# A change to a kernel

A Trainium2 kernel in Tile. Each change is traced through the code before it is run; then its result is given, and at the end why.

## The inputs

From the reference program:

~~~python
D_MODEL = 2048
BATCH = 1
SEQ = 256
DEPTH = 1
HEAD_DIM = 128
N_HEADS = 4
BRANCH_WIDTH = N_HEADS * HEAD_DIM
N_BRANCHES = 4
DIFF_DIM = HEAD_DIM // 2
IDX_HEADS = 16
IDX_DIM = 64
TOPK_MAX = 256
DILATED_CONFIGS = ((128, 1), (512, 4), (2048, 16))
N_BUCKETS = 32
MAX_DISTANCE = 2048
BLOCK_Q = 128
RMS_EPS = 1e-6
N_BIAS_HEADS = 3 * N_HEADS
QKV_COLS = 3 * BRANCH_WIDTH
IN_SIZES = (N_BRANCHES * BRANCH_WIDTH, N_BRANCHES * D_MODEL, QKV_COLS, IDX_HEADS * IDX_DIM,
            IDX_DIM, IDX_HEADS, QKV_COLS, N_HEADS, QKV_COLS, QKV_COLS)
IN_OFFSETS = tuple(int(o) for o in np.cumsum(IN_SIZES)[:-1])
N_IN = int(sum(IN_SIZES))
MIX_WIDTH = D_MODEL
GROUP_WIDTH = MIX_WIDTH // 4
N_HEADS_PER_MIXER = GROUP_WIDTH // HEAD_DIM
CHUNK = 128
SHORT_CONV = 3
CONFORMER_CONV = 31
POOL_WINDOWS = (2, 4, 8, 16)
POOL_GROUP = GROUP_WIDTH // len(POOL_WINDOWS)
D_FF = ((8 * D_MODEL // 3 + 255) // 256) * 256
PLE_DIM = 256
EPS = 1e-6
A_COLS = 2 * GROUP_WIDTH
def setup_inputs(seed=0):
    out = dict(first_inputs(seed))
    for name, value in second_inputs(seed + 1).items():
        if name != "x":
            out[name + "_2"] = value
    return out
def setup_inputs(seed=0):
    import zlib
    import numpy as np
    out = dict(_drawn_inputs(seed))
    spreads = {}
    factors = {'diff_lk1': 5.892,
     'diff_lq2': 6.225,
     'diff_subln_w': 3.534,
     'sgu_ln_g_2': 6.134,
     'sgu_ln_b_2': 33.152,
     'sgu_b_2': 4.474,
     'cf_conv_b_2': 5.005,
     'cf_ln_g_2': 3.726,
     'cf_ln_b_2': 8.0,
     'norm_ple_g_2': 34.9,
     'pool_scale_2': 3.158,
     'norm_ffn_g_2': 3.449}
    for name, (base, spread) in spreads.items():
        noise = np.random.default_rng([zlib.crc32(name.encode()), seed]).standard_normal(out[name].shape)
        drawn = base * np.exp(spread * noise) if base else spread * noise
        out[name] = jnp.asarray(drawn.astype(out[name].dtype))
    for name, factor in factors.items():
        out[name] = (out[name] * factor).astype(out[name].dtype)
    return out
~~~

## The kernel

This version passes the check below. Parts that the changes do not touch are left out, as marked.

~~~python
import math
from contextlib import ExitStack
import numpy as np
import concourse.bass as bass
import concourse.tile as tile
from concourse import mybir
F32 = mybir.dt.float32
F32R = mybir.dt.float32r
AF = mybir.ActivationFunctionType
ALU = mybir.AluOpType
AX = mybir.AxisListType
PSUM = bass.MemoryType.PSUM
DRAM = bass.MemoryType.DRAM
P = 128
T = 256
D = 2048
KD = D // P
NB = 4
BW = 512
FF = 5632
CH = 512
# ... lines 22 to 29 left out
NHL = 3
# ... lines 31 to 34 left out
def shape_constants():
# ... lines 36 to 47 left out
    mult = ((d <= 128).astype(int) + ((d % 4 == 0) & (d <= 512)) + ((d % 16 == 0) & (d <= 2048))) * (dist >= 0)
# ... lines 49 to 61 left out
    for g, w in enumerate(POOL_WINDOWS):
# ... lines 63 to 78 left out
NCOL = sum(n for _, n in COLS)
# ... lines 80 to 84 left out
def layouts(inputs):
    cols = np.concatenate([np.asarray(inputs[n]).reshape(-1, P) for n, _ in COLS]).T
# ... lines 87 to 104 left out
    def step(self):
        if not self.done:
            try:
                next(self.gen)
            except StopIteration:
                self.done = True
    def finish(self):
        while not self.done:
            self.step()
FFN_PLAN = dict(
# ... lines 115 to 120 stand in the diff
    order=("P1", "r0", "r1", "P5", "bl", "P6", "P3", "P7", "l0", "Q4", "l1", "P2", "br"),
    sums=(("b11", "b12", "r1", "after"), ("b12", "b22", "r1", "after"), ("b11", "b22", "bl", "before"), ("b11", "b21", "P3", "before")),
    ends=("P3", "l1"),
    late=("P2", "P5", "Q4", "bl"),
)
class Load:
    def __init__(self, src, nk, ncols):
        self.src, self.nk, self.ncols = src, nk, ncols
        self.v = None
    def flat(self):
        return self.v.rearrange("p k n -> p (k n)")
class Unit:
    def __init__(self, src, nk, ncols, fn, load=None):
        self.nk, self.ncols, self.fn = nk, ncols, fn
        self.load = load or Load(src, nk, ncols)
        self.loads = [] if src is None else [self.load]
# ... lines 137 to 139 left out
        self.before, self.after = [], []
        self.late = False
class Kernel:
# ... lines 143 to 147 left out
    def add(self, gen, slow=False, name=None):
        lane = self.slow if slow else self.fast
        t = Task(gen, lane)
        lane.append(t)
        if name is not None:
            self.named[name] = t
        return t
# ... lines 155 to 164 left out
    def need(self, name):
        t = self.named[name]
        while not t.done:
            f = t.lane[0]
            f.finish()
            t.lane.remove(f)
    def gemm(self, w, kts, lhs, evac, fresh=None, need=None, sizes=(4,), add=True, bank=None):
        groups, i = [], 0
        while i < len(kts):
            size = sizes[min(len(groups), len(sizes) - 1)]
            groups.append(kts[i : i + size])
            i += size
        st, units = {}, []
        for gi, g in enumerate(groups):
            r, o = divmod(g[0][0], 4)
            src = w[r][:, o * CH : (o + len(g)) * CH].rearrange("p (k n) -> p k n", n=CH)
            def fn(hi, lo, gi=gi, g=g):
                if gi == 0 and fresh is not None:
                    fresh()
                if need is not None:
                    self.need(need(gi))
                if gi == 0:
                    st["ps"] = [bank() if bank else self.mm() for _ in range(2)]
                    st["lhs"] = lhs()
                last = gi == len(groups) - 1
                for i, (_, lk) in enumerate(g):
                    for m in range(2):
                        self.product(st["ps"][m], st["lhs"], lk, m, hi[:, i, :], lo[:, i, :], gi == 0 and i == 0, last and i == len(g) - 1)
                if last:
                    evac(st["ps"])
            units.append(Unit(src, len(g), CH, fn))
        if add:
            self.units += units
        return units
    def product(self, ps, lhs, k, m, hi, lo, first, last):
        nc, (xh, xl), ts = self.nc, lhs, slice(m * P, m * P + P)
# ... lines 201 to 203 left out
    def plan_loads(self):
        items = self.units
        for i, u in enumerate(items):
            for x in u.loads:
                x.need, x.unit = i, u
            u.load.last = i
            for pair in u.before + u.after:
                for x in pair:
                    x.last = i
        windows = [(items.index(u) + NHL - 1, items.index(v)) for u, v in self.windows]
        free = [-1] * (NRAW + NWIDE)
        loads = [x for u in items for x in u.loads]
        for x in loads:
            x.slot = min(range(NRAW), key=lambda n: free[n])
            x.after = free[x.slot]
            for u, v in windows:
                if u < x.need and x.last < v:
                    n = min(range(NRAW, NRAW + NWIDE), key=lambda n: free[n])
                    if max(free[n], u) < x.after:
                        x.slot, x.after = n, max(free[n], u)
            assert x.after < x.need
            free[x.slot] = x.last
        return loads
    def run_units(self):
        nc, total = self.nc, len(self.units)
        loads, hl = self.plan_loads(), {}
        def fetch(j):
            while loads and loads[0].after <= j:
                x = loads.pop(0)
                pool = self.pw if x.slot < NRAW else self.pS
# ... lines 234 to 236 left out
                for n in x.unit.parts if x.unit.load is x else [x.nk]:
                    first = x.unit is self.units[0]
                    if x.unit.load is x and not first:
                        x.unit.beside(k, k + n)
                    nc.sync.dma_start(out=x.v[:, k : k + n, :], in_=x.src[:, k : k + n, :])
# ... lines 242 to 244 left out
        def plus(pairs):
            for x, y in pairs:
                nc.vector.tensor_tensor(out=x.flat(), in0=x.flat(), in1=y.flat(), op=ALU.add)
        fetch(-1)
        for j in range(total + NHL - 1):
            q = j - (NHL - 1)
            late = j < total and self.units[j].late
            if late:
                self.units[q].fn(*hl.pop(q))
            if j < total:
# ... lines 255 to 258 left out
                plus(u.before)
                vv = u.load.flat()
                k = 0
                for n in u.parts:
                    u.pre(k, k + n)
                    o = slice(k * u.ncols, (k + n) * u.ncols)
                    nc.scalar.copy(out=hi[:, o], in_=vv[:, o])
                    nc.vector.tensor_tensor(out=lo[:, o], in0=vv[:, o], in1=hi[:, o].bitcast(F32), op=ALU.subtract)
                    k += n
                plus(u.after)
                hl[j] = [x[:, :c].rearrange("p (k n) -> p k n", k=u.nk) for x in (hi, lo)]
            if q >= 0:
                if not late:
# ... lines 272 to 278 stand in the diff
        b11, b12, b21, b22 = (Load(src(w, r), 4, CH) for r in range(2) for w in (wl, wr))
        def product(key, x, hi, lo, first):
            xh, xl = x
            for k in range(4):
                for i, (x_, w_) in enumerate(((xh, lo), (xh, hi), (xl, hi))):
                    nc.tensor.matmul(
                        st[key], x_[:, k, :], w_[:, k, :], start=first and k + i == 0, stop=k == 3 and i == 2, skip_group_check=True
                    )
        def bank(key):
            st[key] = self.mm()
        def keep(key, src, scale):
            st[key] = self.pS.tile([P, CH], F32, tag="sn", name="sn", bufs=4)
            nc.scalar.activation(out=st[key], in_=st[src], func=AF.Copy, scale=scale)
# ... lines 292 to 297 stand in the diff
            nc.scalar.copy(out=st["b"], in_=st["a"])
        def p5(hi, lo):
            if need is not None:
                self.need(need)
            bank("c")
            product("c", forms()["F5"], hi, lo, True)
            keep("s5", "c", 1.0)
        def p6(hi, lo):
            product("b", forms()["F6"], hi, lo, False)
            keep("s2", "b", -1.0)
        def p7(hi, lo):
            product("b", forms()["F7"], hi, lo, False)
            bank("d")
            nc.scalar.activation(out=st["d"], in_=st["b"], func=AF.Copy, scale=-1.0)
        def left_done():
            st["left"] = st.get("left", 0) + 1
            if st["left"] == 4:
                evac_l((st["a"], st["b"]))
        def q4(hi, lo):
            product("b", block(1, 1), hi, lo, False)
            left_done()
        def p2(hi, lo):
            product("a", block(1, 0), hi, lo, False)
# ... lines 321 to 326 stand in the diff
                    then()
            return Unit(src(w, r), 4, CH, fn)
        form = lambda load, fn: Unit(None, 4, CH, fn, load)
        it = {
            "P1": form(b11, p1),
            "P5": form(b11, p5),
            "P3": form(b22, lambda hi, lo: product("c", forms()["F3"], hi, lo, False)),
            "P6": form(b11, p6),
            "P2": form(b21, p2),
            "P7": form(b12, p7),
            "l0": rest(wl, 2, "ab", left_done),
            "l1": rest(wl, 3, "ab", left_done),
            "Q4": form(b11, q4),
        }
        it["r0"], it["r1"] = rest(wr, 2, "cd"), rest(wr, 3, "cd")
        ends = [lambda: evac_r(0, st["c"], st["s2"]), lambda: evac_r(1, st["d"], st["s5"])]
        return it, ends, dict(b11=b11, b12=b12, b21=b21, b22=b22)
    def weave(self, pairs, plan, more=None):
        def then(u, f):
            fn = u.fn
            def both(hi, lo):
                fn(hi, lo)
# ... lines 349 to 355 stand in the diff
            own.update(old)
            seq = [own[k] for k in plan["order"]]
            for x, y, k, when in plan["sums"]:
                u = own[k]
                (u.before if when == "before" else u.after).append((ld[x], ld[y]))
            for key, x in ld.items():
                for u in seq:
                    if u.load is x or any(x in p for p in u.before + u.after):
                        if u.load is x:
                            u.loads.insert(0, x)
                        else:
                            u.loads.append(x)
                        break
            for k in plan["late"]:
                own[k].late = True
            for k, f in zip(plan["ends"], ends):
                then(own[k], f)
            self.units += seq
            old, ends = {k: it[k] for k in ("r0", "r1")}, after
        self.units += [old["r0"], old["r1"]]
        for f in ends:
            then(old["r1"], f)
    def forms_of(self, lhs, out):
        nc = self.nc
        hi, lo = lhs
        f = self.pS.tile([P, 4, 2, 4, P], F32R, tag="forms", name="forms")
        for n, key in enumerate(("F5", "F6", "F3", "F7")):
            out[key] = (f[:, n, 0], f[:, n, 1])
        for k in (0, 2):
            x = []
            for r in range(2):
                t = self.pS.tile([P, CH], F32, tag="sn", name="fx", bufs=4).rearrange("p (k t) -> p k t", k=2)
                ks = slice(4 * r + k, 4 * r + k + 2)
                nc.vector.tensor_tensor(out=t, in0=hi[:, ks, :].bitcast(F32), in1=lo[:, ks, :].bitcast(F32), op=ALU.add)
                x.append(t)
            s = [self.pS.tile([P, CH], F32, tag="sn", name="fs", bufs=4).rearrange("p (f k t) -> p f k t", f=2, k=2) for _ in range(2)]
            s5, s6, s3, s7 = s[0][:, 0], s[0][:, 1], s[1][:, 0], s[1][:, 1]
            a11, a21, a12, a22 = x[0][:, :, 0:P], x[0][:, :, P:T], x[1][:, :, 0:P], x[1][:, :, P:T]
            sub = lambda o, p, q: nc.vector.tensor_tensor(out=o, in0=p, in1=q, op=ALU.subtract)
            sub(s5, a21, a22)
            sub(s7, a11, a21)
            sub(s6, s5, a11)
            nc.vector.tensor_tensor(out=s3, in0=s6, in1=a12, op=ALU.add)
            for src, key in ((s5, "F5"), (s7, "F7"), (s6, "F6"), (s3, "F3")):
                h, l = (y[:, k : k + 2, :] for y in out[key])
# ... lines 401 to 410 stand in the diff
        nc = self.nc
        k = s.shape[-1]
        nc.gpsimd.tensor_scalar(out=out, in0=s, scalar1=1.0 / n, scalar2=EPS, op0=ALU.mult, op1=ALU.add)
        nc.gpsimd.tensor_tensor(out=out, in0=out, in1=self.mhalf[:, :k], op=ALU.pow)
    def split_ps(self, dst, k0, bank, n, scale=None):
        nc = self.nc
        hi, lo = dst
        if scale is None:
            h = hi[:, k0 : k0 + n, :].rearrange("p k t -> p (k t)")
            l = lo[:, k0 : k0 + n, :].rearrange("p k t -> p (k t)")
            nc.scalar.copy(out=h, in_=bank[:, : n * T])
            nc.vector.tensor_tensor(out=l, in0=bank[:, : n * T], in1=h.bitcast(F32), op=ALU.subtract)
            return
        for i in range(n):
            b = bank[:, i * T : (i + 1) * T]
            nc.scalar.activation(out=hi[:, k0 + i, :], in_=b, func=AF.Copy, scale=scale(k0 + i))
            nc.vector.scalar_tensor_tensor(
                out=lo[:, k0 + i, :], in0=b, scalar=scale(k0 + i), in1=hi[:, k0 + i, :].bitcast(F32), op0=ALU.mult, op1=ALU.subtract
            )
    def split_sb(self, dst, k0, src, n):
        nc = self.nc
        hi, lo = dst
        h, l = hi[:, k0 : k0 + n, :], lo[:, k0 : k0 + n, :]
        nc.scalar.copy(out=h, in_=src)
        nc.vector.tensor_tensor(out=l, in0=src, in1=h.bitcast(F32), op=ALU.subtract)
    def turn(self, src, nblk, k0, dst, scale=None):
        for b0 in range(0, nblk, 2):
            bank = self.bank()
            for i in range(2):
                for m in range(2):
                    self.transpose(bank[:, i * T + m * P : i * T + m * P + P], src(m)[:, (b0 + i) * P : (b0 + i + 1) * P])
            self.split_ps(dst, k0 + b0, bank, 2, scale)
    def turn_plain(self, src, dst):
        nc = self.nc
        for b0 in (0, 2):
            bank = self.bank()
            for i in range(2):
                for m in range(2):
                    self.transpose(bank[:, i * T + m * P : i * T + m * P + P], src[:, m, (b0 + i) * P : (b0 + i + 1) * P])
            v = bank.rearrange("p (i t) -> p i t", i=2)
            if b0 == 0:
                nc.scalar.copy(out=dst[:, b0 : b0 + 2, :], in_=v)
            else:
                nc.vector.tensor_copy(out=dst[:, b0 : b0 + 2, :], in_=v)
    def build(self):
        tc, nc, a = self.tc, self.nc, self.a
        with ExitStack() as es:
            es.enter_context(tc.manual_schedule())
            pc = es.enter_context(tc.tile_pool(name="pc", bufs=1))
            self.pw = es.enter_context(tc.tile_pool(name="pw", bufs=3))
            self.pA = es.enter_context(tc.tile_pool(name="pA", bufs=1))
# ... lines 462 to 470 stand in the diff
            self.left1 = ExitStack()
            self.p1 = self.left1.enter_context(tc.tile_pool(name="p1", bufs=1))
            self.right = ExitStack()
            self.mhalf = pc.tile([P, 8], F32, name="mhalf")
            nc.gpsimd.memset(self.mhalf, -0.5)
            self.stat = self.pst.tile([P, 64], F32, name="stat")
            self.rs = self.pst.tile([P, 32], F32, name="rs")
            nc.scalar.copy(out=self.stat[:, 0:8], in_=self.mhalf)
            self.cols = pc.tile([P, NCOL], F32, name="cols")
# ... lines 480 to 494 left out
            for _ in range(6):
# ... lines 496 to 503 left out
    def mm(self):
        self.nmm += self.five
        pool = self.psX if self.five and self.nmm % 5 == 0 else self.psM
        return pool.tile([P, CH], F32, tag="mm", name="mm")
    def to_five(self):
        self.five, self.nmm = True, 0
    def start(self):
# ... lines 511 to 517 left out
        def split(k0, k1):
            for k in range(k0, k1):
                nc.scalar.activation(out=hi[:, k, :], in_=raw[:, k, :], func=AF.Copy, scale=gain(k))
                nc.vector.scalar_tensor_tensor(
                    out=lo[:, k, :], in0=raw[:, k, :], scalar=gain(k), in1=hi[:, k, :].bitcast(F32), op0=ALU.mult, op1=ALU.subtract
                )
        k = 0
        for parts, u in zip(START, self.units):
            u.parts = parts
            u.beside = lambda k0, k1, k=k: load(k + k0, k + k1)
            u.pre = lambda k0, k1, k=k: split(k + k0, k + k1)
# ... lines 529 to 531 left out
        def stats():
            for _ in range(n - 4):
                yield
            part = p1.tile([P, 3, T], F32, name="part")
            for i, (k0, k1) in enumerate(((0, 6), (6, 12), (12, 16))):
                sq = p1.tile([P, 4, 384], F32, tag=("L", "C", "eT")[i], name="sq", bufs=1).rearrange("p s u -> p (s u)")[:, : (k1 - k0) * T]
                nc.scalar.activation(out=sq, in_=raw[:, k0:k1, :].rearrange("p k t -> p (k t)"), func=AF.Square)
                nc.vector.tensor_reduce(out=part[:, i, :], in_=sq.rearrange("p (k t) -> p t k", t=T), axis=AX.X, op=ALU.add)
# ... lines 540 to 542 left out
            for m in range(2):
                for i in range(3):
                    nc.tensor.matmul(bank[:, m : m + 1], part[:, i, m * P : m * P + P], self.ones, start=i == 0, stop=i == 2)
            nc.vector.tensor_copy(out=self.stat[:, 8:10], in_=bank[:, 0:2])
            self.rpow(self.rs[:, 0:2], self.stat[:, 8:10], D)
        self.add(stats(), name="stats")
    def r0(self, m):
        return self.rs[:, m : m + 1]
    def bias_setup(self):
# ... lines 552 to 566 left out
        def gen():
            for _ in range(len(START) + 1):
# ... lines 569 to 578 left out
            for g in range(3):
                src = bass.AP(tensor=base.tensor, offset=base.offset + g * 1536 + 127, ap=[[12 * 384 - 1, P], [384, 4], [1, T]])
                nc.gpsimd.dma_start(out=self.bias[:, g * 4 : g * 4 + 4, :], in_=src)
            nc.gpsimd.dma_start(out=self.upper, in_=a["c_upper"])
            nc.gpsimd.dma_start(out=self.bf, in_=a["fox_b_f"].to_broadcast([P, 4]))
            for i, n in enumerate(("diff_lq1", "diff_lk1", "diff_lq2", "diff_lk2")):
                nc.gpsimd.dma_start(out=self.lamv[:, i, :], in_=a[n].to_broadcast([P, 64]))
            nc.gpsimd.dma_start(out=self.subln, in_=a["diff_subln_w"].to_broadcast([P, P]))
        self.add(gen(), slow=True)
    def softmax4(self, q, k, scale, bias0, bias1, op):
# ... lines 589 to 592 left out
        b0 = self.bank()
        for s in range(4):
            nc.tensor.matmul(b0[:, s * P : s * P + P], q(s)[:, 0:P], k(s)[:, 0:P], start=True, stop=True)
        for i, (bi, sl) in enumerate(bias0):
            o = L[:, sl, 0:P]
            nc.vector.scalar_tensor_tensor(out=o, in0=b0.rearrange("p (s u) -> p s u", s=4)[:, sl], scalar=scale, in1=bi, op0=ALU.mult, op1=op)
        for h in range(2):
# ... lines 600 to 603 left out
            nc.vector.scalar_tensor_tensor(
                out=L[:, 2 * h : 2 * h + 2, P:], in0=b1.rearrange("p (s u) -> p s u", s=2), scalar=scale, in1=bias1(h), op0=ALU.mult, op1=op
# ... lines 606 to 614 left out
    def weigh(self, slots, v, vh, out):
# ... lines 616 to 618 left out
        for j in range(3):
            bank = self.bank()
            for i, s in enumerate(slots):
                self.transpose(bank[:, i * P : i * P + P], L[:, s, j * P : j * P + P])
            w = n * P
            dst = eT[:, j, :n, :].rearrange("p s t -> p (s t)")
            if j == 1:
                nc.vector.tensor_copy(out=dst, in_=bank[:, :w])
            else:
                nc.scalar.copy(out=dst, in_=bank[:, :w])
        yield
        for m in range(2):
            bank = self.bank()
            for i, h in enumerate(vh):
# ... lines 633 to 648 left out
    def first_block_units(self):
# ... lines 650 to 659 left out
        def after_stats(evac):
            def gen(ps):
                evac(ps)
                yield from ()
            return lambda ps: self.add(gen(ps))
        def tok_evac(then):
            def evac(ps):
                self.need("stats")
                t = p1.tile([P, 2, CH], F32, tag="tok", name="tok", bufs=2)
                for m in range(2):
                    nc.scalar.activation(out=t[:, m, :], in_=ps[m], func=AF.Copy, scale=self.r0(m))
                then(t)
            return evac
        def v_evac(key):
            def evac(ps):
                t = p1.tile([P, 2, CH], F32, tag="v", name="v", bufs=2)
                for m in range(2):
                    nc.scalar.activation(out=t[:, m, :], in_=ps[m], func=AF.Copy, scale=self.r0(m))
                st[key] = t
                self.add(self.attend[key](), slow=True, name=key)
# ... lines 680 to 689 left out
        self.gemm(w(C_IQ), kx, xl, after_stats(tok_evac(iq_then(0))), sizes=[sum(p) for p in START])
        self.gemm(w(C_IQ + CH), kx, xl, tok_evac(iq_then(1)))
        self.small_unit()
        def q_then(key):
            def then(t):
                def gen():
                    yield
                    st[key + "q"] = p1.tile([P, 4, T], F32, tag="q", name="qT", bufs=2)
                    self.turn_plain(t, st[key + "q"])
                self.add(gen())
            return then
        def k_then(key):
            def then(t):
                def gen():
                    yield
                    k = [p1.tile([P, 4, T], F32, tag="k", name="kT", bufs=3) for _ in range(2 if key == "diff" else 1)]
                    st[key + "k"] = k
                    if key == "diff":
                        nc.gpsimd.memset(k[0][64:128], 0.0)
                        nc.gpsimd.memset(k[1][0:64], 0.0)
                        for b0 in (0, 2):
                            bank = self.bank()
                            for i in range(2):
                                for m in range(2):
                                    self.transpose(bank[:, i * T + m * P : i * T + m * P + P], t[:, m, (b0 + i) * P : (b0 + i + 1) * P])
# ... lines 715 to 722 left out
        for key, c0 in (("dsa", C_DSA), ("fox", C_FOX), ("diff", C_DIFF), ("dil", C_DIL)):
# ... lines 724 to 767 left out
        order = [(b, c) for b in range(NB) for c in range(4)]
        wg = lambda b, c: w(C_GATE + b * D + c * CH)
        def gate(b, c, fresh=None):
# ... lines 771 to 773 left out
        def right_evac(b, c):
            def part(m, ps, plus):
                nc.vector.tensor_tensor(out=plus, in0=ps, in1=plus, op=ALU.add)
                s = sig[b, c, m] = self.p2.tile([P, CH], F32, tag="sig", name="sig", bufs=4)
                nc.scalar.activation(out=s, in_=plus, func=AF.Sigmoid, scale=self.r0(m))
            return part
        def after(f, fn):
# ... lines 781 to 784 left out
        forms = self.gforms = {}
# ... lines 786 to 788 left out
        pairs = [
# ... lines 790 to 797 left out
        self.windows = [(first, stop)]
# ... lines 799 to 825 left out
    def turn_gen(self, src, k0, dst, scale=None):
        yield
        self.turn(src, 4, k0, dst(), scale)
# ... lines 829 to 839 left out
    def square(self, pool, src, j, scale=1.0):
# ... lines 841 to 846 left out
    def to_merge(self):
# ... lines 848 to 852 left out
        pR = self.right.enter_context(tc.tile_pool(name="pR", bufs=1, side="right"))
        self.R = pR.tile([P, 2, D], F32, name="R")
        self.wide = ExitStack()
        self.pS = self.wide.enter_context(tc.tile_pool(name="pS", bufs=1, side="right"))
        self.add(self.forms_of(self.xT, self.gforms), slow=True, name="gforms")
# ... lines 858 to 867 left out
        self.add(gen(), name=("m", c))
# ... lines 869 to 939 left out
    def bias_slices(self, h0):
        b0 = [(self.bias[:, h0 : h0 + 4, P:T], slice(0, 4))]
# ... lines 942 to 975 left out
        bank = self.bank()
# ... lines 977 to 984 left out
        nc.scalar.copy(out=cum[:4, :], in_=bank[:4, T : 2 * T])
# ... lines 986 to 1004 left out
    def diff(self):
# ... lines 1006 to 1016 left out
        for g in range(2):
            h0 = 2 * g
            bt = self.bias[:, 4 + h0 : 6 + h0, :]
            b0 = [(bt[:, i : i + 1, P:T].to_broadcast([P, 2, P]), slice(2 * i, 2 * i + 2)) for i in range(2)]
# ... lines 1021 to 1050 left out
    def dil(self):
        st = self.st1
        q, k = st["dilq"], st["dilk"][0]
        b0, b1 = self.bias_slices(8)
# ... lines 1055 to 1057 left out
    def to_mixers(self):
# ... lines 1059 to 1061 left out
        p4 = self.p4 = self.left.enter_context(self.tc.tile_pool(name="p4", bufs=1))
        self.oT = self.new_B()
        ld = nc.gpsimd.dma_start
        wr = self.wm = p4.tile([P, 4, P], F32, name="wm")
        ld(out=wr, in_=a["l_sguT"])
# ... lines 1067 to 1075 left out
        nc.gpsimd.affine_select(out=wr, in_=wr, pattern=[[0, 4], [1, P]], compare_op=ALU.is_ge, fill=0.0, base=0, channel_multiplier=-1)
    def second_block_units(self):
# ... lines 1078 to 1087 left out
        def act(key, func):
            def evac(ps):
                t = mx[key] = tok()
                for m in range(2):
                    nc.scalar.activation(out=t[:, m, :], in_=ps[m], func=func, scale=rr(m))
            return evac
        def gated(key, out, pad, then):
            def evac(ps):
                t = mx.pop(key)
# ... lines 1097 to 1118 left out
        def conformer():
# ... lines 1120 to 1123 left out
            for _ in conv_ops(x, acc, 31, self.cols, self.col["cf_conv_w_2"]):
# ... lines 1125 to 1131 left out
            nc.vector.tensor_tensor(out=acc, in0=acc, in1=bank[:, None, :T].to_broadcast([P, 4, T]), op=ALU.subtract)
# ... lines 1133 to 1149 left out
            for ct in range(4):
                nc.scalar.activation(
                    out=acc[:, ct, :], in_=acc[:, ct, :], func=AF.Silu, scale=self.cols[:, g + ct : g + ct + 1], bias=self.cols[:, b + ct : b + ct + 1]
                )
            self.split_sb(self.oT, 8, acc, 4)
        self.gemm(w[6], kx, ul, act("cg", AF.Sigmoid), fresh=self.to_mixers, need=lambda gi: ("u", gi))
        self.gemm(w[5], kx, ul, gated("cg", "hc", 30, lambda: self.add(conformer(), slow=True, name="oc")))
        def sgu_norm():
# ... lines 1158 to 1173 left out
            for m in range(2):
                for h in range(4):
                    j, hs = m * 4 + h, slice(h * P, h * P + P)
                    nc.scalar.activation(out=v[:, m, hs], in_=v[:, m, hs], func=AF.Identity, bias=st[:, j : j + 1], scale=st[:, 8 + j : 9 + j])
# ... lines 1178 to 1194 left out
        def u_evac(ps):
            act("u", AF.Gelu_apprx_tanh)(ps)
            u = mx["u"]
            def gen():
                yield
                sp = mx["sp"]
                for b0 in (0, 2):
                    bank = self.bank()
                    for i in range(2):
                        for m in range(2):
                            self.transpose(bank[:, i * T + m * P : i * T + m * P + P], u[:, m, (b0 + i) * P : (b0 + i + 1) * P])
                    o = sp[:, b0 : b0 + 2, :]
# ... lines 1207 to 1209 left out
        self.gemm(w[1], kx, ul, v_evac)
        self.gemm(w[0], kx, ul, u_evac)
        def shortconv():
# ... lines 1213 to 1215 left out
            for _ in conv_ops(mx["ch"], acc, 3, self.cols, self.col["sc_conv_w_2"]):
                pass
        def bg_evac(ps):
            act("bg", AF.Copy)(ps)
            t = mx["bg"]
            def gen():
                yield
                acc = mx["sc"]
                for b0 in (0, 2):
                    bank = self.bank()
                    for i in range(2):
                        for m in range(2):
                            self.transpose(bank[:, i * T + m * P : i * T + m * P + P], t[:, m, (b0 + i) * P : (b0 + i + 1) * P])
                    o = acc[:, b0 : b0 + 2, :]
# ... lines 1230 to 1232 left out
        self.gemm(w[2], kx, ul, act("h", AF.Copy))
        self.gemm(w[4], kx, ul, gated("h", "ch", 2, lambda: self.add(shortconv())))
        self.gemm(w[3], kx, ul, bg_evac)
        def d_evac(ps):
            act("d", AF.Copy)(ps)
            z = mx["d"]
            def gen():
                yield
                pt = tr()
                for g0 in (0, 2):
# ... lines 1243 to 1251 left out
                    (nc.scalar.copy if g0 else nc.vector.tensor_copy)(out=pt[:, g0 : g0 + 2, :], in_=v)
                yield
                for g0 in (0, 2):
# ... lines 1255 to 1258 left out
                    self.split_ps(self.oT, 12 + g0, bank, 2, lambda k: self.cols[:, ps_ + k - 12 : ps_ + k - 11])
            self.add(gen(), name="od")
        self.gemm(w[7], kx, ul, d_evac)
        def mo_evac(c):
            def evac(ps):
                cs = slice(c * CH, c * CH + CH)
                if c == 0:
                    self.yT2 = self.new_A()
                for m in range(2):
                    r = self.R[:, m, cs]
# ... lines 1269 to 1271 left out
                self.add(self.turn_gen(lambda m: self.R[:, m, cs], 4 * c, lambda: self.yT2, self.wcol("norm_ffn_g_2")), name=("h2", c))
# ... lines 1273 to 1278 left out
        kts = kx[:8] + kx[12:16] + kx[8:12]
        us = [self.gemm(wo[c], kts, lambda: self.oT, mo_evac(c), need=lambda gi: names[gi], add=False) for c in range(4)]
        self.units += us[0][:2] + us[1][:2] + [us[0][2], us[1][2], us[0][3], us[1][3]] + us[2] + us[3]
        self.ffn_units()
    def to_ffn(self):
        self.left.close()
        self.left = ExitStack()
        self.p5 = self.left.enter_context(self.tc.tile_pool(name="p5", bufs=1))
        self.wide = ExitStack()
        self.pS = self.wide.enter_context(self.tc.tile_pool(name="pS", bufs=1))
    def to_tail(self):
        self.wide.close()
        nc, a = self.nc, self.a
        p6 = self.p6 = self.left.enter_context(self.tc.tile_pool(name="p6", bufs=1))
# ... lines 1293 to 1295 left out
        nc.gpsimd.dma_start(out=self.fg, in_=a["final_norm_g_2"][None, :].to_broadcast([P, D]))
        t = p6.tile([P, 2, 2, T], F32R, name="pT")
        self.pT = (t[:, 0], t[:, 1])
        def gen():
            for _ in range(4):
                yield
            self.split_sb(self.pT, 0, pt, 2)
        self.add(gen(), slow=True, name="pT")
    def ffn_units(self):
        nc, a = self.nc, self.a
# ... lines 1306 to 1312 stand in the diff
                nc.scalar.activation(out=s, in_=ps[m], func=AF.Silu, scale=r3(m))
        def up_evac(g, i):
            def part(m, ps, plus=None):
                s = sg[m]
                if plus is not None:
                    nc.vector.tensor_tensor(out=plus, in0=ps, in1=plus, op=ALU.add)
                    ps = plus
                nc.vector.scalar_tensor_tensor(out=s, in0=ps, scalar=r3(m), in1=s, op0=ALU.mult, op1=ALU.mult)
                if m == 1:
# ... lines 1322 to 1328 stand in the diff
        def down_evac(g, c):
            def evac(ps):
                cs = slice(c * CH, c * CH + CH)
                for m in range(2):
                    r = self.R[:, m, cs]
                    nc.vector.tensor_tensor(out=r, in0=r, in1=ps[m], op=ALU.add)
                if g < 2:
                    return
                for m in range(2):
                    self.square(self.p6, self.R[:, m, cs], m * 4 + c)
                if c == 0:
                    self.y3T = self.new_A()
                self.add(self.turn_gen(lambda m: self.R[:, m, cs], 4 * c, lambda: self.y3T, self.wcol("norm_ple_g_2")), name=("h3", c))
                if c == 3:
# ... lines 1343 to 1368 stand in the diff
        def pg_evac(ps):
            for m in range(2):
                s = sg[m] = self.p5.tile([P, CH], F32, tag="sg", name="sg", bufs=2)
                nc.scalar.activation(out=s, in_=ps[m], func=AF.Sigmoid, scale=r4(m))
        def pp_evac(c):
            def evac(ps):
                cs = slice(c * CH, c * CH + CH)
                for m in range(2):
                    r, s = self.R[:, m, cs], sg[m]
# ... lines 1378 to 1380 left out
                def gen():
                    yield
                    for m in range(2):
                        r = self.R[:, m, cs]
                        nc.vector.tensor_tensor(out=r, in0=r, in1=self.fg[:, cs], op=ALU.mult)
                    if c == 2:
                        part = self.stat[:, 8:16].rearrange("p (m c) -> p m c", c=4)[:, :, 0:3]
                        nc.vector.tensor_reduce(out=self.stat[:, 60:62], in_=part, axis=AX.X, op=ALU.add)
# ... lines 1389 to 1391 left out
        for c in range(3):
            self.gemm(wpg[c], kx, lambda: self.y3T, pg_evac, need=(lambda gi: ("h3", gi)) if c == 0 else None)
            self.gemm(wpp[c], [(0, 0), (1, 1)], lambda: self.pT, pp_evac(c), need=(lambda gi: "pT") if c == 0 else None)
        cs = slice(3 * CH, D)
        gate = self.gemm(wpg[3], kx, None, None, add=False)
        proj = self.gemm(wpp[3], [(0, 0), (1, 1)], None, None, add=False)
        units, kept, ps = gate + proj, {}, {}
        def tile_of(m, i):
            hi, lo = kept[i]
            if i == 0:
                ps["g", m] = self.mm()
# ... lines 1403 to 1405 left out
            if i == 3:
                ps["s"] = self.p5.tile([P, CH], F32, tag="sg", name="sg", bufs=2)
                nc.scalar.activation(out=ps["s"], in_=ps["g", m], func=AF.Sigmoid, scale=r4(m))
            if i == 4:
                pp = self.mm()
                for k in range(2):
                    self.product(pp, self.pT, k, m, hi[:, k, :], lo[:, k, :], k == 0, k == 1)
                r, s = self.R[:, m, cs], ps["s"]
# ... lines 1414 to 1417 left out
        for i, u in enumerate(units):
# ... lines 1419 to 1428 left out
    def finish(self, m):
# ... lines 1430 to 1435 left out
        for c in range(4):
            cs = slice(c * CH, c * CH + CH)
            r = self.R[:, m, cs]
            if c % 2 == 0:
                nc.scalar.activation(out=r, in_=r, func=AF.Copy, scale=s)
# ... lines 1441 to 1448 left out
).split()
def kernel(**inputs):
    import concourse.bacc as bacc
    from concourse.bass_utils import run_bass_kernel_spmd
# ... lines 1453 to 1466 left out
~~~

## The check

Each version is built for the chip and then run in the instruction-level simulator with its race detector on. The run must end, and the outputs must be finite and agree with the reference within bounds. A version can fail by a data race, a semaphore race, a deadlock, NaN or inf, wrong values, a read of memory that it has not written, or a refusal by the build. The simulator fills memory that was never written with NaN and refuses most reads of bytes that still belong to an earlier tile. Tile gives a tile its slot at its first write; tiles of one tag take their slots in the order in which the code first writes them, while other ready work may be reordered; a deadlock over slots is found when the kernel is built.

## Change 1, to the kernel above

~~~diff
--- before.py
+++ after.py
@@ -115,6 +115,12 @@
     order=("r0", "P1", "P5", "r1", "P3", "P6", "P2", "P7", "l0", "l1", "Q4"),
     sums=(("b11", "b12", "P1", "after"), ("b11", "b22", "r1", "after"), ("b12", "b22", "P6", "after"), ("b11", "b21", "l1", "before")),
     ends=("P6", "P7"),
+    late=("P5", "l1"),
+)
+DOWN_PLAN = dict(
+    order=("r0", "P1", "P5", "r1", "P3", "P6", "P2", "P7", "l0", "Q4", "l1"),
+    sums=(("b11", "b12", "P1", "after"), ("b11", "b22", "r1", "after"), ("b12", "b22", "P6", "after"), ("b11", "b21", "l0", "before")),
+    ends=("P3", "P6"),
     late=("P5", "l1"),
 )
 GATE_PLAN = dict(
@@ -272,7 +278,7 @@
                     self.units[q].fn(*hl.pop(q))
                 self.pump()
             fetch(j)
-    def pair_units(self, wl, wr, lhs, forms, evac_l, evac_r, need=None):
+    def pair_units(self, wl, wr, lhs, forms, evac_l, evac_r, need=None, rows=None):
         nc = self.nc
         src = lambda w, r: w[r].rearrange("p (k n) -> p k n", n=CH)
         st = {}
@@ -292,6 +298,9 @@
         def block(r, m):
             return [x[:, 4 * r : 4 * r + 4, m * P : m * P + P] for x in lhs()]
         def p1(hi, lo):
+            if rows is not None:
+                self.need(rows(0))
+                self.need(rows(1))
             bank("a")
             bank("b")
             product("a", block(0, 0), hi, lo, True)
@@ -321,6 +330,8 @@
             left_done()
         def rest(w, r, keys, then=None):
             def fn(hi, lo):
+                if rows is not None:
+                    self.need(rows(r))
                 for m, key in enumerate(keys):
                     product(key, block(r, m), hi, lo, False)
                 if then is not None:
@@ -349,7 +360,9 @@
                 f()
             u.fn = both
         old, ends = dict(zip(("r1", "r0"), (self.units.pop(), self.units.pop()))), ()
+        plans = plan if isinstance(plan, list) else [plan] * len(pairs)
         for n, (it, after, ld) in enumerate(pairs):
+            plan = plans[n]
             if more:
                 old["bl"], old["br"] = more[n]
             own = {k: u for k, u in it.items() if k not in ("r0", "r1")}
@@ -401,10 +414,81 @@
                 nc.scalar.copy(out=h, in_=src)
                 nc.vector.tensor_tensor(out=l, in0=src, in1=h.bitcast(F32), op=ALU.subtract)
             yield
-    def bank(self):
+    def form_place(self, tag, lhs, out):
+        f = self.pS.tile([P, 3, 2, 4, P], F32R, tag=tag, name="forms")
+        for n, key in enumerate(("F5", "F6", "F3")):
+            out[key] = (f[:, n, 0], f[:, n, 1])
+        out["F7"] = tuple(x[:, 0:4, P:T] for x in lhs)
+    def sum_tools(self, lhs, out):
+        nc = self.nc
+        def part(v, w, r, m, op):
+            for x in lhs:
+                nc.vector.tensor_tensor(out=v, in0=w, in1=x[:, 4 * r : 4 * r + 4, m * P : m * P + P].bitcast(F32), op=op)
+                w = v
+        def split(key, v):
+            h, l = out[key]
+            nc.scalar.copy(out=h, in_=v)
+            nc.vector.tensor_tensor(out=l, in0=v, in1=h.bitcast(F32), op=ALU.subtract)
+        return part, split
+    def sums_of(self, lhs, out, s, pause):
+        part, split = self.sum_tools(lhs, out)
+        for key, r, m, op in (("F5", 1, 1, ALU.subtract), ("F6", 0, 0, ALU.subtract), ("F3", 1, 0, ALU.add)):
+            part(s, s, r, m, op)
+            split(key, s)
+            for _ in range(pause):
+                yield
+    def forms_in_banks(self, lhs, out, plain):
+        nc = self.nc
+        self.form_place("forms", lhs, out)
+        part, split = self.sum_tools(lhs, out)
+        def whole(r, m):
+            h, l = (x[:, 4 * r : 4 * r + 4, m * P : m * P + P].bitcast(F32) for x in lhs)
+            v = self.bank().rearrange("p (k t) -> p k t", k=4)
+            nc.vector.tensor_tensor(out=v, in0=h, in1=l, op=ALU.add)
+            return v
+        yield from self.sums_of(lhs, out, whole(0, 1), 1)
+        s = whole(0, 0)
+        part(s, s, 0, 1, ALU.subtract)
+        for _ in range(plain):
+            yield
+        split("F7", s)
+    def turn_forms(self, src, i, dst, out):
+        nc = self.nc
+        yield
+        if i == 0:
+            self.form_place("aforms", dst, out)
+            part, split = self.sum_tools(dst, out)
+            x = []
+            for m in range(2):
+                x.append(self.bank(m).rearrange("p (k t) -> p k t", k=4))
+                for k in range(4):
+                    self.transpose(x[m][:, k], src(m)[:, k * P : k * P + P])
+            out["a11"] = tuple(t[:, 0:4, 0:P] for t in dst)
+            split("a11", x[0])
+            out["s"] = x[1]
+            yield
+            s = x[0]
+            part(s, x[1], 0, 0, ALU.subtract)
+            h, l = out["F7"]
+            nc.scalar.activation(out=h, in_=s, func=AF.Copy, scale=-1.0)
+            nc.vector.scalar_tensor_tensor(out=l, in0=s, scalar=-1.0, in1=h.bitcast(F32), op0=ALU.mult, op1=ALU.subtract)
+        else:
+            for b0 in (0, 2):
+                bank = self.bank(1 + b0 // 2)
+                for j in range(2):
+                    for m in range(2):
+                        self.transpose(bank[:, j * T + m * P : j * T + m * P + P], src(m)[:, (b0 + j) * P : (b0 + j + 1) * P])
+                self.split_ps(dst, 4 + b0, bank, 2)
+            yield
+            yield from self.sums_of(dst, out, out["s"], 2)
+    def bank(self, n=None):
         self.nat += 1
-        pool = self.psX if not self.five and self.nat % 4 == 0 else self.psA
-        return pool.tile([P, CH], F32, tag="mm" if pool is self.psX else "at", name="at")
+        if not self.five and self.nat % 4 == 0:
+            return self.psX.tile([P, CH], F32, tag="mm", name="at")
+        if n is None:
+            n = self.nps % 3
+            self.nps += 1
+        return self.psA.tile([P, CH], F32, tag=f"at{n}", name="at")
     def transpose(self, out, in_):
         self.nc.tensor.transpose(out, in_, self.ident[: in_.shape[0], : in_.shape[0]])
     def rpow(self, out, s, n):
@@ -462,9 +546,9 @@
             self.pst = es.enter_context(tc.tile_pool(name="pst", bufs=1))
             self.psM = es.enter_context(tc.tile_pool(name="psM", bufs=4, space=PSUM))
             self.psX = es.enter_context(tc.tile_pool(name="psX", bufs=1, space=PSUM))
-            self.psA = es.enter_context(tc.tile_pool(name="psA", bufs=3, space=PSUM))
+            self.psA = es.enter_context(tc.tile_pool(name="psA", bufs=1, space=PSUM))
             self.five = False
-            self.nat = self.nmm = 0
+            self.nat = self.nmm = self.nps = 0
             self.pd = es.enter_context(tc.tile_pool(name="pd", bufs=1, space=DRAM))
             self.left = ExitStack()
             self.py = self.left.enter_context(tc.tile_pool(name="py", bufs=1))
@@ -1306,7 +1390,7 @@
         kx = [(k, k) for k in range(KD)]
         wg, wu, wd = a["t_w_gate_2"], a["t_w_up_2"], a["t_w_down_2"]
         r3 = lambda m: self.rs[:, 6 + m : 7 + m]
-        sg, forms = {}, {}
+        sg, forms, aforms = {}, {}, {}
         def gate_evac(ps):
             for m in range(2):
                 s = sg[m] = self.p5.tile([P, CH], F32, tag="sg", name="sg", bufs=2)
@@ -1322,7 +1406,10 @@
                     t = [sg[0], sg[1]]
                     if i == 0:
                         self.actT = self.new_B()
-                    self.add(self.turn_gen(lambda m: t[m], 4 * i, lambda: self.actT), name=("act", g, i))
+                    if g < 2 and i < 2:
+                        self.add(self.turn_forms(lambda m: t[m], i, self.actT, aforms), name=("act", g, i))
+                    else:
+                        self.add(self.turn_gen(lambda m: t[m], 4 * i, lambda: self.actT), name=("act", g, i))
             return part
         def both(part):
             return lambda ps: [part(m, ps[m]) for m in range(2)]
@@ -1343,26 +1430,40 @@
                     self.total(58, 0, 2)
                     self.rpow(self.rs[:, 10:12], self.stat[:, 58:60], D)
             return evac
+        def down_right(c):
+            def part(m, ps, plus):
+                r = self.R[:, m, c * CH : (c + 1) * CH]
+                nc.vector.tensor_tensor(out=r, in0=r, in1=ps, op=ALU.add)
+                nc.vector.tensor_tensor(out=r, in0=r, in1=plus, op=ALU.add)
+            return part
+        def fresh():
+            self.to_ffn()
+            self.add(self.forms_in_banks(self.yT2, forms, 2), name="forms")
+        lhs, act, pairs, plans = lambda: self.yT2, lambda: self.actT, [], []
         c0 = 0
         for g, n in enumerate((4, 4, 3)):
-            lhs, pairs = lambda: self.yT2, []
             for i in range(n):
                 if g == 0 and i == 0:
-                    def fresh():
-                        self.to_ffn()
-                        self.add(self.forms_of(self.yT2, forms), name="forms")
                     ffn0 = self.gemm(wg[0], kx, lhs, gate_evac, fresh=fresh, need=lambda gi: ("h2", gi))[0]
                     self.gemm(wu[0], kx, lhs, both(up_evac(0, 0)))
                 else:
                     need = "forms" if g == 0 and i == 1 else None
                     pairs.append(self.pair_units(wg[c0 + i], wu[c0 + i], lhs, lambda: forms, gate_evac, up_evac(g, i), need))
-            self.weave(pairs, FFN_PLAN)
-            kts = [(c0 * 4 + k, k) for k in range(4 * n)]
-            for c in range(4):
-                tail = g == 2 and c == 0
-                us = self.gemm(wd[c], kts, lambda: self.actT, down_evac(g, c), fresh=self.to_tail if tail else None, need=lambda gi, g=g: ("act", g, gi))
-                if tail:
-                    self.windows.append((ffn0, us[0]))
+                    plans.append(FFN_PLAN)
+            if g < 2:
+                for c in (0, 2):
+                    rows = lambda r, g=g, c=c: ("act", g, r)
+                    wds = [w_[4 * g : 4 * g + 4] for w_ in (wd[c], wd[c + 1])]
+                    pairs.append(self.pair_units(*wds, act, lambda: aforms, down_evac(g, c), down_right(c + 1), None, rows))
+                    plans.append(DOWN_PLAN if c == 0 else FFN_PLAN)
+            else:
+                self.weave(pairs, plans)
+                kts = [(c0 * 4 + k, k) for k in range(4 * n)]
+                for c in range(4):
+                    tail = c == 0
+                    us = self.gemm(wd[c], kts, act, down_evac(g, c), fresh=self.to_tail if tail else None, need=lambda gi, g=g: ("act", g, gi))
+                    if tail:
+                        self.windows.append((ffn0, us[0]))
             c0 += n
         wpg, wpp = a["t_w_ple_gate_2"], a["t_w_ple_proj_2"]
         r4 = lambda m: self.rs[:, 10 + m : 11 + m]
~~~

### Trace

1. The diff, hunk by hunk.
   - `DOWN_PLAN`: a new unit order, sums and ends.
   - `pair_units(..., rows=None)`, `p1` and `rest`: new `self.need(rows(...))` calls.
   - `weave`: accepts a list of plans, one per pair.
   - New helpers `form_place`, `sum_tools`, `sums_of`, `forms_in_banks`, `turn_forms`. SBUF tags "forms" and "aforms" are [P,3,2,4,P]; F7 moves into the `[:, 0:4, P:T]` block of the lhs; PSUM banks serve as scratch.
   - `bank(n=None)`: psA tag "at" becomes "at0", "at1", "at2".
   - psA pool: `bufs=3` becomes `bufs=1`; counter `nps` is added.
   - `ffn_units`: `aforms`; `turn_forms` for g<2, i<2; `down_right`; down projections of groups 0 and 1 become pairs; one `weave` at the end.

2. PSUM count. psM has 4 banks, psX 1, and psA now has three tags of one buffer each, so 3. The total is 8, which fits. The meaning changes, though: each of at0, at1 and at2 has a single slot, so a second tile on a tag waits for the first tile's last access.

3. Plans. `pairs` and `plans` are built outside the g loop, and `self.weave(pairs, plans)` runs once at g=2, with 4+2+4+2+3 = 15 nominal pairs less the plain first one, 14. Both lists are appended together, so lengths agree. The old r0/r1 popped first are still the last two units of `wu[0]`, because nothing else joins `self.units` before the weave. `plan = plans[n]` shadows the argument only after `plans` is made. This closes.

4. Right half of the down pair. The ends of pair n attach to pair n+1. For down c=0 the ends being run belong to FFN pair i=3: "P3" runs m=0 and "P6" runs m=1, which adds ("act", g, 3). Unit l1 asks `need(rows(3))` and stands last in DOWN_PLAN, after P6. l0 asks row 2, and act(g,2) was added one pair earlier. P1 asks rows 0 and 1, added earlier still. The previous c and d are complete after r1, which precedes P3. This closes.

5. Does F7 in `yT2[:, 0:4, P:T]` overwrite a block that is still needed? The pair products use `block(0,0)`, `block(1,0)`, `block(1,1)` and rows 2 and 3; block (0,1) is not read by them. The plain `wg[0]` and `wu[0]` gemms do read it, in their unit 0. `forms_in_banks` yields three times in `sums_of` and twice for `plain=2`, so F7 is written on the sixth step. With one step per unit that falls after unit 5 at the earliest, while `wu[0]` group 0 is unit 4. The pump body is left out, so the rate is not visible; P5's forced `need("forms")` comes after that group in any case.

6. Operand legality. `part` takes one PSUM input and one SBUF input: `in0=w` is a bank or scratch and `in1=x[...]` is SBUF. The Trainium skill's PSUM page allows VectorE at most one PSUM tensor input, and this keeps to it. `whole` reads two SBUF inputs and writes fp32 PSUM. `down_right` takes R and one bank, then R and `plus`, an SBUF "sn" tile. The F7 sign: x[0] becomes a21 − a11, and scale −1.0 gives a11 − a21. This closes.

7. `turn_forms` with i=0, in five mode, traced on tags. `x.append(self.bank(m))` for m=0 gives at0 and for m=1 gives at1. Four transposes fill each. x[0] is the a11 block and x[1] the a21 block. `split("a11", x[0])` writes the actT block. Then `out["s"] = x[1]` keeps the at1 tile. After the yield, `part(s, x[1], 0, 0, ALU.subtract)` writes F7 into at0, and `split`-like instructions read at0. At the end at0 has no later reader; at1 is still needed as `out["s"]`.

8. `turn_forms` with i=1, one pair later. Does it keep off at1?
   - b0=0: `bank = self.bank(1 + b0 // 2)` is `self.bank(1)`, tag at1.
   - b0=2: `self.bank(2)`, tag at2.
   - After both, `yield from self.sums_of(dst, out, out["s"], 2)` reads and writes the old at1 tile.

   So a second at1 tile gets its first write, the transposes for b0=0, while the first at1 tile still has accesses to come, and `bufs=1` gives the tag one slot.

9. Can other ready work break that? The new at1 tile's transposes wait for the old tile's release. The release waits for `part(s, s, 1, 1, ALU.subtract)` and the later F6 and F3 steps on `out["s"]`. The first of these reads `dst[:, 4:8, P:T]`. Rows k = 4 and 5 of it are written by `self.split_ps(dst, 4 + b0, bank, 2)` at b0=0, which reads the new at1 tile. The data dependence itself closes the cycle: transposes → split_ps → F5 sum → release of at1 → transposes. No reordering can satisfy it.

10. Could the escape path through psX apply? `if not self.five and self.nat % 4 == 0` would move a tile only when five is off. The place that calls `to_five` is left out. With five on, every call goes to its named tag and the cycle is certain. With five off, the cycle still stands unless one of the two at1 calls happens to fall on a multiple of four, in group 0 and again in group 1.

11. Remaining places. `forms_in_banks` holds one rotating bank over three yields, but takes its second only after `sums_of` has ended, and no act task exists before r1, which follows P5's `need("forms")`. The second group's `new_B` first write comes after down c=2's r0 and r1, which run in the next pair before its P7. SBUF goes up by one 12 KiB "aforms" less 4 KiB from "forms"; pS's total cannot be formed from the printed lines.

12. Weighing. The plans, needs, signs and PSUM count hold. The at1 cycle in steps 8 and 9 is fixed by tag, buffer count and data dependence, and arises at ("act", 0, 1). The slot search is expected to find it when the kernel is built, as a deadlock, ahead of any run-time check.

Verdict before the run: it deadlocks (chance of passing: 4 in 100).

### Result

The version deadlocked.

~~~text
DeadlockException: Deadlock detected!
Tile at_9326 (needed by I-9327, InstMatmult from kernel.py::493) is waiting for a slot of tag 'at1' of pool 'psA' (bufs=1); all of that tag's slots are held by at_8964.
Tile raw_9374 (needed by I-9375, InstDMACopy from kernel.py::247) is waiting for a slot of tag 'raw0' of pool 'pw' (bufs=1); all of that tag's slots are held by raw_9253.
If the tiles on a line above must be live at the same time, raise bufs= for their tag or give some of them another tag.
  line 1564, in kernel: with tile.TileContext(nc) as tc:
~~~

## Trying a fix

Step 8 found it, and step 9 closes the cycle: the waiting tile at_9326 is the b0=0 tile of `self.bank(1 + b0 // 2)`, and the holder at_8964 is the kept `out["s"]`, with bufs=1 on 'at1'. The stalled load raw_9374 on 'raw0' likely only follows from it.

~~~diff
--- before.py
+++ after.py
@@ -475,5 +475,5 @@
         else:
             for b0 in (0, 2):
-                bank = self.bank(1 + b0 // 2)
+                bank = self.bank(b0)
                 for j in range(2):
                     for m in range(2):
~~~

`self.bank(b0)` gives at0 and at2. The i=0 branch has finished with at0 by its last step, so neither tile waits on the kept at1 tile, in group 0 or group 1. The next act task should start only after `sums_of` ends. PSUM stays at eight banks. The remaining risks are a rotating bank taken from a left-out line while at1 is held, the pump rate around F7, or a later fault that the deadlock hid. Chance of passing: 80 in 100.

The patched version passed the check.

The run confirms that the new tag choice removes the deadlock and that no later fault fails the check; the patched version was not run on a chip. It cures the fault and takes back nothing of the change. The b0 = 0 transposes now wait for the last read of x[0] in at0. `self.bank(2)` for both b0 would serve too by the same argument, untested, but would give up the overlap between the two new banks.

## Why change 1 failed

The rule comes from the code and the build's message: a tag with one slot cannot hold two tiles that must be live together, and waiting does not help when the kept tile's remaining use needs the new tile's data. Before the change, psA had one tag "at" with `bufs=3`, and `turn_gen` left no bank for a later task to use.

On a chip. The build stops while the instructions are being ordered, so no program exists and nothing reaches a chip.

The trace in hindsight. Steps 8 and 9 decided it, and they hold. Recounted: 4 + 1 + 3 = 8 banks, 3 + 2 + 4 + 2 + 3 = 14 pairs, and 12 KiB for "aforms".

Step 10 rested on the left-out call of `to_five`. The message settles that doubt for the reported tiles, since both stand on a tag of psA and not in psX's bank. It does not say whether the task is ("act", 0, 1), so that placing stays likely. Step 5's pump rate and step 11's SBUF total also rest on left-out lines; the patched version differs only in the tag of one scratch bank, and it passed. The trace did not foresee the raw0 line. Step 7 calls the value written into at0 F7; it is a21 − a11, the negative of F7, as step 6 has it, and the scale of −1.0 turns it into F7. The cycle does not depend on this.

To carry over. When a rotating PSUM tag is split into fixed tags of one buffer, list which tile stays live while a later tile of its tag is first written, and check that no remaining use of the kept tile depends on the new tile's writes, through data or through an order that is fixed.
